# A change to a kernel

A Trainium2 kernel in Tile. Each change is traced through the code before it is run; then its result is given, and at the end why.

## The inputs

From the reference program:

~~~python
D_MODEL = 1024
BATCH = 1
SEQ = 2048
DEPTH = 1
D_MIX = 2 * D_MODEL
D_POOL = D_MIX // 2
D_MLSTM = D_MIX - D_POOL
POOL_WINDOWS = (2, 4, 8, 16)
N_POOL_GROUPS = len(POOL_WINDOWS)
POOL_GROUP_DIM = D_POOL // N_POOL_GROUPS
N_HEADS = 4
HEAD_DIM = D_MLSTM // N_HEADS
QKV_BLOCK = 4
N_QKV_BLOCKS = D_MLSTM // QKV_BLOCK
CONV_WIDTH = 5
CHUNK = 128
N_DIRS = 2
EPS = 1e-6
NEG_INF = -1e30
kernel_name = "hymba_pool_mlstm_bidir_block"
_drawn_inputs = setup_inputs
def setup_inputs(seed: int = 0) -> dict:
    key = jax.random.key(seed)
    ks = jax.random.split(key, 20)
    nrm = jax.random.normal
    f32 = jnp.float32
    x = nrm(ks[0], (BATCH, SEQ, D_MODEL), f32)
    norm_in_g = 1.0 + 0.1 * nrm(ks[1], (DEPTH, D_MODEL), f32)
    w_in = nrm(ks[2], (DEPTH, D_MODEL, 2 * D_MIX), f32) * D_MODEL ** -0.5
    pool_w = nrm(ks[3], (DEPTH, N_POOL_GROUPS, POOL_GROUP_DIM, POOL_GROUP_DIM), f32) * POOL_GROUP_DIM ** -0.5
    pool_scale = 1.0 + 0.1 * nrm(ks[4], (DEPTH, D_POOL), f32)
    conv_w = nrm(ks[5], (DEPTH, CONV_WIDTH, D_MLSTM), f32) * CONV_WIDTH ** -0.5
    conv_b = 0.01 * nrm(ks[6], (DEPTH, D_MLSTM), f32)
    w_q = nrm(ks[7], (DEPTH, N_QKV_BLOCKS, QKV_BLOCK, QKV_BLOCK), f32) * QKV_BLOCK ** -0.5
    w_k = nrm(ks[8], (DEPTH, N_QKV_BLOCKS, QKV_BLOCK, QKV_BLOCK), f32) * QKV_BLOCK ** -0.5
    w_v = nrm(ks[9], (DEPTH, N_QKV_BLOCKS, QKV_BLOCK, QKV_BLOCK), f32) * QKV_BLOCK ** -0.5
    w_gates = nrm(ks[10], (DEPTH, N_DIRS, 3 * D_MLSTM, 2 * N_HEADS), f32) * (3 * D_MLSTM) ** -0.5
    b_i = 0.1 * nrm(ks[11], (DEPTH, N_DIRS, N_HEADS), f32)
    b_f = jnp.linspace(3.0, 6.0, N_HEADS, dtype=f32) + 0.1 * nrm(ks[12], (DEPTH, N_DIRS, N_HEADS), f32)
    b_gates = jnp.concatenate([b_i, b_f], axis=-1)
    mh_norm_w = 1.0 + 0.1 * nrm(ks[13], (DEPTH, D_MLSTM), f32)
    skip_w = 1.0 + 0.1 * nrm(ks[14], (DEPTH, D_MLSTM), f32)
    w_out = nrm(ks[15], (DEPTH, D_MIX, D_MODEL), f32) * D_MIX ** -0.5
    norm_out_g = 1.0 + 0.1 * nrm(ks[16], (D_MODEL,), f32)
    return {"x": x, "norm_in_g": norm_in_g, "w_in": w_in, "pool_w": pool_w, "pool_scale": pool_scale,
            "conv_w": conv_w, "conv_b": conv_b, "w_q": w_q, "w_k": w_k, "w_v": w_v,
            "w_gates": w_gates, "b_gates": b_gates, "mh_norm_w": mh_norm_w, "skip_w": skip_w,
            "w_out": w_out, "norm_out_g": norm_out_g}
def setup_inputs(seed=0):
    import zlib
    import numpy as np
    out = dict(_drawn_inputs(seed))
    spreads = {}
    factors = {'conv_b': 4.176}
    for name, (base, spread) in spreads.items():
        noise = np.random.default_rng([zlib.crc32(name.encode()), seed]).standard_normal(out[name].shape)
        drawn = base * np.exp(spread * noise) if base else spread * noise
        out[name] = __import__('jax').numpy.asarray(drawn.astype(out[name].dtype))
    for name, factor in factors.items():
        out[name] = (out[name] * factor).astype(out[name].dtype)
    return out
~~~

## The kernel

This version passes the check below. Parts that the changes do not touch are left out, as marked.

~~~python
from contextlib import ExitStack
import numpy as np
import concourse.bass as bass
import concourse.tile as tile
from concourse import mybir
from concourse.masks import make_identity
from concourse._compat import with_exitstack
F32 = mybir.dt.float32
F32R = mybir.dt.float32r
AF = mybir.ActivationFunctionType
ALU = mybir.AluOpType
PSUM = bass.MemoryType.PSUM
DRAM = bass.MemoryType.DRAM
P = 128
S = 2048
D = 1024
KT = D // P
NB = 4
BT = S // NB
NH = 4
HD = 256
NC = S // P
E = HD + 2
# ... lines 24 to 27 left out
FIRST = 7 * P
HALO = S // 2 - FIRST + 2
def edge_factors():
    cols = []
    spans = []
    for w in WINDOWS:
        left = (w - 1) // 2
        right = w - 1 - left
# ... lines 36 to 42 left out
def hymba_block(ctx, tc, xT, x, w_in, wpxT, pool_w, bqT, bkT, bvT, bv, w_g, b_g, par, edge, w_out, g_out, out):
    nc = tc.nc
    def open_pool(stack, name, bufs=1, side="left", **kw):
        return stack.enter_context(tc.tile_pool(name=name, bufs=bufs, side=side, reuse_waits="tile", **kw))
    cpool = open_pool(ctx, "cpool")
    dram = ctx.enter_context(tc.tile_pool(name="dram", bufs=1, space=DRAM))
# ... lines 49 to 53 left out
    sz_s = dram.tile([8, P, S], F32, name="sz_s")
# ... lines 55 to 66 left out
    par_sb = cpool.tile([P, 8, 10], F32, name="par_sb")
# ... lines 68 to 72 left out
    ob = open_pool(ctx, "ob", bufs=4)
    pga = ExitStack()
    gap = open_pool(pga, "gap")
    gacc = gap.tile([P, NC, 16], F32, name="gacc")
    bg = gap.tile([P, 16], F32, name="bg")
    def split(src, hi, lo, lo_eng, hi_eng=None):
        if hi_eng is None:
            nc.scalar.copy(hi, src)
        else:
            hi_eng.tensor_copy(hi, src)
        lo_eng.tensor_tensor(lo, src, hi.bitcast(F32), op=ALU.subtract)
    PRODUCTS = ("P1", "P5", "P6", "P2", "P7", "P3", "P4")
    keep = ExitStack()
    kp = open_pool(keep, "kp")
# ... lines 87 to 91 left out
    ap = open_pool(ph1, "ap", side="right")
    psp = open_pool(ph1, "psp", side="right", space=PSUM)
    bstack = {k: ExitStack() for k in reversed(PRODUCTS)}
    bpool = {k: open_pool(stack, f"b{k}", side="right") for k, stack in bstack.items()}
    B, A, raw, sums = {}, {}, {}, {}
    ordered = []
    def pe(ins):
        return tc.keep_in_program_order(ins) if ordered else ins
    def load_raw(u):
# ... lines 101 to 107 stand in the diff
        a11, a12, a21, a22 = w1[:, :4], w1[:, 4:], w2[:, :4], w2[:, 4:]
        x, y, op_ = {"P5": lambda: (a21, a22, ALU.add), "P6": lambda: (sums["P5"], a11, ALU.subtract),
# ... lines 110 to 136 stand in the diff
        if k in ("P1", "P5", "P6"):
            pending.append(lambda: snap(k, ps))
        elif k == "P4":
            pending.append(lambda: put(1, 0, ps, None))
        else:
# ... lines 142 to 149 stand in the diff
            xs[t, kt] = pool.tile([P, BT], F32, name=f"x{t}{kt}")
            nc.sync.dma_start(out=xs[t, kt], in_=xT[2 * p + t][:, kt, :])
    def squares(t, kt):
        sq = ob.tile([P, BT], F32, name="op")
        nc.scalar.activation(sq, xs[t, kt], AF.Square)
        if kt == 0:
            rn[t] = xq[t].tile([P, BT], F32, name=f"rn{t}")
# ... lines 157 to 159 left out
    def norm_sums(pool, t):
        ss = psg.tile([P, 512], F32, name="pg")
        for i in range(4):
            nc.tensor.matmul(ss[:, i:i + 1], lhsT=rn[t][:, i * P:(i + 1) * P], rhs=ones[:, 0:1], start=True, stop=True)
        rs[t] = pool.tile([P, 4], F32, name=f"rs{t}")
        nc.vector.tensor_scalar(rs[t], ss[:, 0:4], 1.0 / D, EPS, op0=ALU.mult, op1=ALU.add)
        nc.gpsimd.tensor_tensor(rs[t], rs[t], mhalf, op=ALU.pow)
    def norm_spread(t):
        rb = psg.tile([P, BT], F32, name="pg")
        for i in range(4):
            nc.tensor.matmul(rb[:, i * P:(i + 1) * P], lhsT=rs[t][:, i:i + 1].to_broadcast([P, P]), rhs=ident,
                             start=True, stop=True)
        nc.scalar.copy(rn[t], rb)
# ... lines 173 to 227 stand in the diff
    def load_maps(p, i):
        mv = mvs[i] = hwp.tile([P, 2, 16 + P], F32, name="mv", bufs=4)
        if p:
# ... lines 231 to 233 left out
        for name, src in (("k", bkT), ("v", bvT)):
            t[name] = hwp.tile([P, P], F32, name=f"bl{name}")
            nc.sync.dma_start(out=t[name], in_=src[i])
        wq = t["q"] = hwp.tile([P, P + 48], F32, name="blq")
# ... lines 238 to 240 left out
    def make_maps(i):
        mv, t = mvs[i], small.pop(i)
# ... lines 243 to 246 left out
        nc.tensor.matmul(pg[:, P + 16:P + 32], lhsT=t["v"], rhs=wq[:, P + 32:], start=True, stop=True)
        nc.scalar.copy(mv[:, 0, :16], pg[:, P:P + 16])
        nc.scalar.mul(mv[:, 0, 16:], pg[:, :P], HD ** -0.5)
# ... lines 250 to 256 stand in the diff
        else:
# ... lines 258 to 268 stand in the diff
    def conv_silu(p, i, a, n):
        c, m = cs[i, a], n * P
        nc.scalar.activation(c[:, :m], c[:, :m], AF.Silu, bias=par_sb[:, i, 5:6])
        nc.sync.dma_start(out=cT_s[i][:, a:a + m], in_=c[:, :m])
    def headwise(p, i, a, n, v):
        h, half, j = i // 2, i % 2, a // P
        src, off, dst = (mxs[i], at(p, a), v_s) if v else (cs.pop((i, a)), 0, kk_s)
        w = P + 2 if v and half else P
        st = sp.tile([P, 4, 16 + P + 2], F32, name="tokst", bufs=3)
        if w > P:
            nc.gpsimd.memset(st[:, :, 16 + P:17 + P], 1.0)
            nc.gpsimd.memset(st[:, :, 17 + P:], 0.0)
        for e2 in range(0, n, 2):
            m = min(2, n - e2)
            ps = psk.tile([P, 2, 16 + P], F32, name="hw")
            for e in range(m):
                o = off + (e2 + e) * P
                nc.tensor.matmul(ps[:, e, :], lhsT=src[:, o:o + P], rhs=mvs[i][:, v], start=True, stop=True)
            nc.scalar.copy(st[:, e2:e2 + m, :16 + P], ps[:, :m])
        gb = gacc[:, j:j + n, :]
        nc.gpsimd.tensor_tensor(gb, gb, st[:, :n, :16], op=ALU.add)
        nc.sync.dma_start(out=dst[h][:, j:j + n, half * P:half * P + w], in_=st[:, :n, 16:16 + w])
        if not v:
            toks[i, a] = st
    def keys_across(p, i, a, n):
        kk = toks.pop((i, a))
# ... lines 295 to 301 stand in the diff
    def put_mx(p, u):
        def put(e, t, ps, other):
            i = 2 * u[1] + e
# ... lines 305 to 307 left out
            a = at(p, p * S // 2 + t * BT)
            dst = mxs[i][:, a:a + BT]
            if other is None:
                nc.scalar.copy(dst, ps)
            else:
                nc.vector.tensor_tensor(dst, ps, other, op=ALU.add)
            if p == 0 and t == 1:
                nc.sync.dma_start(out=mt_s[i], in_=mxs[i][:, FIRST:])
        made = set()
        return put
    def put_z(p, u):
        def put(e, t, ps, other):
# ... lines 320 to 336 stand in the diff
                nc.gpsimd.memset(ux[:, W16 + S // 2:], 0.0)
                nc.gpsimd.tensor_copy(sz[:, :W8], szt[:, i])
            else:
                nc.gpsimd.memset(ux[:, W8:W16], 0.0)
        def put(e, t, ps, other):
            if not got:
                begin()
            ux, sz = got
            if e == 0:
# ... lines 346 to 354 stand in the diff
        i = u[1]
        g = i // 2
        win = WINDOWS[g]
        left = (win - 1) // 2
        if p == 0:
            nc.gpsimd.tensor_copy(uxt[:, i], ux[:, S // 2:S // 2 + W16])
            nc.gpsimd.tensor_copy(szt[:, i], sz[:, S // 2:S // 2 + W8])
        n_out = S // 2 + (W8 if p else -W8)
        xv = ux[:, :n_out + 2 * W8] if p else ux[:, W8:W8 + n_out + 2 * W8]
        sv = sz[:, :n_out] if p else sz[:, W8:W8 + n_out]
        tot, span, n = xv, n_out + 2 * W8, 1
# ... lines 366 to 372 stand in the diff
        o = W8 - left
        e0, nl, e1, nr = SPANS[g]
        if p:
            nc.vector.tensor_tensor(tot[:, o + n_out - nr:o + n_out], tot[:, o + n_out - nr:o + n_out],
                                    ed[:, e1:e1 + nr], op=ALU.mult)
        elif nl:
            nc.vector.tensor_tensor(tot[:, o:o + nl], tot[:, o:o + nl], ed[:, e0:e0 + nl], op=ALU.mult)
        nc.vector.scalar_tensor_tensor(xv[:, W8:W8 + n_out], in0=tot[:, o:o + n_out], scalar=1.0 / win,
                                       in1=xv[:, W8:W8 + n_out], op0=ALU.mult, op1=ALU.subtract)
        yield
        nc.vector.scalar_tensor_tensor(sv, in0=xv[:, W8:W8 + n_out], scalar=par_sb[:, i, 6:7], in1=sv,
                                       op0=ALU.mult, op1=ALU.mult)
        a = S // 2 - W8 if p else 0
        nc.sync.dma_start(out=yp_s[i][:, a:a + n_out], in_=sv)
    def gate_rows(gp):
# ... lines 388 to 397 left out
        nc.vector.scalar_tensor_tensor(e, in0=fx2, scalar=-1.0, in1=fx2, op0=ALU.mult, op1=ALU.max)
        nc.scalar.activation(e, e, AF.Exp, scale=-1.0)
# ... lines 400 to 402 left out
        nc.vector.tensor_tensor(z, z, e, op=ALU.mult)
        z2 = gp.tile([P, P], F32, name="z2")
        nc.vector.tensor_tensor(z2, z, z, op=ALU.mult)
        yield
        acc = gp.tile([P, P], F32, name="acc")
        nc.vector.tensor_scalar(acc, z2, 1.0 / 17, 1.0 / 15, op0=ALU.mult, op1=ALU.add)
# ... lines 409 to 414 stand in the diff
        lf = gp.tile([P, NC, 8], F32, name="lf")
        nc.vector.scalar_tensor_tensor(lf.rearrange("p a b -> p (a b)"), in0=acc, scalar=-2.0, in1=fx2,
                                       op0=ALU.mult, op1=ALU.add)
        yield
        lfr = gp.tile([P, 2, NC, 4], F32, name="lfr")
        lir = gp.tile([P, 2, NC, 4], F32, name="lir")
        nc.vector.tensor_copy(lfr[:, 0], lf[:, :, 0:4])
        nc.vector.tensor_copy(lir[:, 0], gacc[:, :, 0:4])
# ... lines 423 to 429 stand in the diff
        pb = psg.tile([P, 512], F32, name="pg")
        nc.tensor.matmul(pb[:, :64], lhsT=le, rhs=lfr2[:, :64], start=True, stop=True)
        nc.tensor.matmul(pb[:, 64:P], lhsT=ge, rhs=lfr2[:, 64:], start=True, stop=True)
        b_tok = gp.tile([P, P], F32, name="b_tok")
        nc.vector.tensor_copy(b_tok, pb[:, :P])
        nc.vector.tensor_tensor(a_tok, lir2, b_tok, op=ALU.subtract)
        yield
# ... lines 437 to 441 left out
        for n in (1, 2, 4, 8, 16, 32, 64):
            g2 = gp.tile([P, P], F32, name="g2", bufs=2)
            nc.vector.tensor_copy(g2, gT)
# ... lines 445 to 450 stand in the diff
        yield
        pr = psg.tile([P, 512], F32, name="pg")
        nc.tensor.matmul(pr[:, 0:1], lhsT=lfr2, rhs=ones[:, 0:1], start=True, stop=True)
# ... lines 454 to 456 left out
        yield
# ... lines 458 to 461 left out
        yield
        mrow = gp.tile([1, 2, NC + 1, 4], F32, name="mrow")
        nc.vector.memset(mrow, 0.0)
        la4 = rows[:, 0].rearrange("p (d s h) -> p d s h", d=2, s=NC)
        ll4 = rows[:, 1].rearrange("p (d s h) -> p d s h", d=2, s=NC)
        glr = gp.tile([1, 2, NC, 4], F32, name="glr")
# ... lines 468 to 473 stand in the diff
        decr = gp.tile([1, 2, NC, 4], F32, name="decr")
        nc.vector.tensor_tensor(decr, mpr, glr, op=ALU.subtract)
        flat = lambda t: t.rearrange("p a b c -> p (a b c)")
        nc.scalar.activation(flat(decr), flat(decr), AF.Exp)
        yield
# ... lines 479 to 485 left out
        yield
        ngl = gp.tile([P, 1], F32, name="ngl")
        nc.vector.tensor_scalar(ngl, mg[:, 1:2], -1.0, None, op0=ALU.mult)
# ... lines 489 to 492 left out
        nc.scalar.activation(wr, gm, AF.Exp, scale=-1.0, bias=mg[:, 0:1])
# ... lines 494 to 496 left out
        yield
# ... lines 498 to 501 left out
        nc.scalar.activation(em_tok, em_tok, AF.Exp, scale=-1.0)
        nc.vector.tensor_copy(ws_tok, pr[:, 2 * P:3 * P])
    events = {}
    def at_slot(g, where, what, *args):
        events.setdefault((g, where), []).append(lambda: what(*args))
    def run_events(g, where):
# ... lines 508 to 547 stand in the diff
    def fold_steps(n):
        for _ in range(n):
            next(folds, None)
    def start_gates():
        nonlocal psg
        pmp.close()
        left["g"] = ExitStack()
        gates["pool"] = open_pool(left["g"], "gp")
        psg = open_pool(left["g"], "psq", bufs=2, space=PSUM)
        gates["rows"] = gate_rows(gates["pool"])
    def gate_step():
        if "rows" in gates and next(gates["rows"], "end") == "end":
# ... lines 560 to 667 stand in the diff
    pga.close()
    cbp = open_pool(ctx, "cbp", bufs=16)
    wst = open_pool(ctx, "wst", bufs=3)
    psu = open_pool(ctx, "psu", space=PSUM)
# ... lines 672 to 681 stand in the diff
        t["kw"] = t["pool"].tile([P, HD], F32, name="kw")
        nc.scalar.activation(t["kw"], t["k"], AF.Copy, scale=ws_tok[:, t["r"]:t["r"] + 1])
    def update(t, prev, pool, name, bufs):
        ps = psu.tile([P, 2, 512], F32, name="upd")
        for m in range(2):
            ms = slice(m * P, (m + 1) * P)
            pe(nc.tensor.matmul(ps[:, m, :E], lhsT=t["kw"][:, ms], rhs=t["v"], start=True, stop=True))
        new = pool.tile([P, 2, E], F32, name=name, bufs=bufs)
        if prev is None:
            nc.vector.tensor_copy(new, ps[:, :, :E])
        else:
            r = t["r"]
            nc.vector.scalar_tensor_tensor(new, in0=prev, scalar=dec_bc[:, r:r + 1], in1=ps[:, :, :E],
                                           op0=ALU.mult, op1=ALU.add)
        return new
    cb, bkv = {}, {}
    def backward(h, j):
        cb[h, j - 1] = update(bkv.pop((h, j)), cb.get((h, j)), cbp, "cb", 16)
    op = go = None
# ... lines 701 to 712 stand in the diff
            backward(*f)
            if firsts and firsts[0] in bkv:
                weigh_keys(bkv[firsts[0]])
    weights, wo, chores = {}, {}, []
    def load_out(half, n, queue=nc.sync):
        staged = []
        def load(kt):
            k0 = half * D + kt * P
            staged.append(wst.tile([P, 512], F32, name="wost"))
            queue.dma_start(out=staged[-1], in_=w_out[k0:k0 + P, n * 512:(n + 1) * 512])
        def parts(kt):
            hi = wo[n].tile([P, 512], F32R, name=f"woh{kt}{n}")
            lo = wo[n].tile([P, 512], F32R, name=f"wol{kt}{n}")
            split(staged[kt], hi, lo, nc.vector)
            weights[half, n].append((hi, lo))
        weights[half, n] = []
        for i in range(10):
            if i < 8:
                chores.append(lambda kt=i: load(kt))
            if i > 1:
                chores.append(lambda kt=i - 2: parts(kt))
    ys = {}
    def load_y(half, j):
        js = slice(j * P, (j + 1) * P)
        y = yp.tile([P, 8, P], F32, name="y", bufs=1)
# ... lines 738 to 740 left out
        def part(k):
            ks = slice(k * 2, k * 2 + 2)
# ... lines 743 to 748 left out
    def out_product(y, half, n, o, nxt, last):
        yh, yl = finish_y(y)
        ps = pso.tile([P, 512], F32, name="po")
        for kt in range(8):
            while len(weights[half, n]) <= kt:
                chores.pop(0)()
            hi, lo = weights[half, n][kt]
# ... lines 756 to 770 left out
    def fillers():
        first = [(0, 0), (0, 1), (1, 0), (1, 1)]
        tiles = [(n, j) for j in range(2, NC - 2) for n in range(2)]
        last = [(n, j + NC - 2) for n, j in first]
        pooled = [(0, *p) for p in first + tiles + last]
        pieces = pooled + [(1, *p) for p in first + [(n, j) for j in range(2, NC) for n in range(2)]]
# ... lines 777 to 782 left out
        for i, (half, n, j) in enumerate(pieces):
# ... lines 784 to 790 left out
            nxt = keys[i + 1:i + (3 if keys[i + 1:i + 2] == keys[i:i + 1] else 2)]
# ... lines 792 to 819 left out
        for _ in range(n):
            if not next(parcels, None):
                break
    held = {}
    def load_step(h, j):
# ... lines 825 to 828 left out
                held[name] = fp.tile([P, 2, 2 * P], F32, name=name, bufs=2 if name == "kkT" else 3)
                nc.sync.dma_start(out=held[name], in_=src[hs, :, ts].rearrange("a p t -> p a t"))
        tj = slice((j % 2) * P, (j % 2 + 1) * P)
        kkT, cT, sz = (held[name][:, :, tj] for name in ("kkT", "cT", "sz"))
# ... lines 833 to 856 left out
            pe(nc.tensor.matmul(sT[:, :P], lhsT=a["kkT"][:, m, :], rhs=a["cT"][:, m, :], start=(m == 0),
                                stop=(m == 1)))
# ... lines 859 to 912 left out
        a["py"] = pss.tile([P, 2, P], F32, name="py")
        for m in range(2):
            pe(nc.tensor.transpose(a["py"][:, m, :], a["hh"][:, m * P:(m + 1) * P], ident))
# ... lines 916 to 927 left out
        eng.tensor_tensor(yt, yt, a["sz"], op=ALU.mult)
# ... lines 929 to 935 left out
    live = {}
    def get(s):
        return live.get(s) if 0 <= s < steps else None
    def behind(s):
        h, j = divmod(s, NC)
        return (h + 1, NC - j) if 0 <= h and h + 1 < NH and j else None
    ordered.append(True)
    yp = fp = None
    def room(k):
        nonlocal yp, fp
        if k == 1:
            wo[0] = open_pool(ctx, "wo0")
            load_out(0, 0, nc.scalar)
        elif k == 3:
            yp = open_pool(ctx, "yp", bufs=2)
            ys[0, 0] = load_y(0, 0)
        elif k == 5:
            fp = open_pool(ctx, "fp", bufs=3)
            live[0] = load_step(0, 0)
            live[1] = load_step(0, 1)
        for _ in range(6):
            if chores:
                chores.pop(0)()
# ... lines 959 to 976 stand in the diff
    ph1.close()
    tp = open_pool(ctx, "tp", bufs=2)
    wo[1] = open_pool(ctx, "wo1")
    pb = ExitStack()
    bp = open_pool(pb, "bp", bufs=2, side="right")
    psn = open_pool(ctx, "psn", space=PSUM)
    pss = open_pool(ctx, "pss", space=PSUM)
    V, G = nc.vector, nc.gpsimd
    order = (
        ("store", 3, V), ("denominators_2", 1), ("ratio_0", 1),
# ... lines 987 to 990 left out
        ("exponentials", -1), ("weigh", -2, G), ("normalise_0", 1), ("weigh_scores", -1), ("fill_rest", 0),
# ... lines 992 to 994 left out
    pieces = dict(
# ... lines 996 to 998 left out
        transposes=transpose_step, join=join, store=store_step)
    for n, piece in (("denominators", denominators), ("moments", moments), ("normalise", normalise)):
        pieces.update({f"{n}_{k}": lambda t, *e, k=k, piece=piece: piece(t, k, *e) for k in range(4)})
    backs = dict(back_keys=weigh_keys)
    def run(span):
# ... lines 1004 to 1068 left out
def kernel(**inputs):
# ... lines 1070 to 1072 left out
    arrays, args = {}, []
    for name, a in _layout(**{k: np.asarray(v) for k, v in inputs.items()}).items():
        a = np.ascontiguousarray(a)
        arrays[f"in_{name}"] = a
        args.append(nc.dram_tensor(f"in_{name}", a.shape, mybir.dt.from_np(a.dtype), kind="ExternalInput").ap())
# ... lines 1078 to 1082 left out
~~~

## The check

Each version is built for the chip and then run in the instruction-level simulator with its race detector on. The run must end, and the outputs must be finite and agree with the reference within bounds. A version can fail by a data race, a semaphore race, a deadlock, NaN or inf, wrong values, a read of memory that it has not written, or a refusal by the build. The simulator fills memory that was never written with NaN and refuses most reads of bytes that still belong to an earlier tile. Tile gives a tile its slot at its first write; tiles of one tag take their slots in the order in which the code first writes them, while other ready work may be reordered; a deadlock over slots is found when the kernel is built.

## Change 1, to the kernel above

~~~diff
--- before.py
+++ after.py
@@ -101,7 +101,7 @@
         kind, i = u
         n = {"m": 16, "z": 24}.get(kind)
         for e, t in enumerate((wp_s[i], w_in[8 + i]) if n is None else (w_in[n + 2 * i], w_in[n + 1 + 2 * i])):
-            raw[u, e] = ap.tile([P, KT, P], F32, name=f"w{e}")
+            raw[u, e] = ap.tile([P, KT, P], F32, name=f"w{e}", bufs=2)
             nc.sync.dma_start(out=raw[u, e], in_=t)
     def sum_a(u, k):
         w1, w2 = raw[u, 0], raw[u, 1]
@@ -110,27 +110,32 @@
                      "P7": lambda: (a11, a21, ALU.subtract), "P3": lambda: (a12, sums["P6"], ALU.subtract)}[k]()
         sums[k] = ap.tile([P, 4, P], F32, name="sum", bufs=3)
         nc.gpsimd.tensor_tensor(sums[k], x, y, op=op_)
-    def prepare_a(u, k):
+    def high_a(u, k):
         v = {"P1": raw[u, 0][:, :4], "P2": raw[u, 0][:, 4:], "P4": raw[u, 1][:, 4:]}
-        hi = ap.tile([P, 4, P], F32R, name=f"ah{k}")
-        lo = ap.tile([P, 4, P], F32R, name=f"al{k}")
-        split(v[k] if k in v else sums[k], hi, lo, nc.vector)
-        A[k] = (hi, lo)
-    banks, snaps, pending = {}, {}, []
+        v = v[k] if k in v else sums[k]
+        hi = ap.tile([P, 4, P], F32R, name="ah", bufs=4)
+        nc.scalar.copy(hi, v)
+        A[u, k] = (hi, v)
+    def low_a(u, k):
+        hi, v = A[u, k]
+        lo = ap.tile([P, 4, P], F32R, name="al", bufs=4)
+        nc.vector.tensor_tensor(lo, v, hi.bitcast(F32), op=ALU.subtract)
+        A[u, k] = (hi, lo)
+    banks, snaps, pending, late = {}, {}, [], []
     def snap(name, ps):
         snaps[name] = ap.tile([P, BT], F32, name=name)
         nc.scalar.copy(snaps[name], ps)
-    def product(k, put, middle):
+    def product(u, k, put, between):
         if k == "P1":
             banks["y"] = psp.tile([P, BT], F32, name="psy", bufs=2)
         bank = "x" if k == "P2" else "z" if k in ("P5", "P3") else "y"
         if k in ("P5", "P2"):
             banks[bank] = psp.tile([P, BT], F32, name=f"ps{bank}")
         ps, first = banks[bank], k in ("P1", "P5", "P2")
-        (ah, al), (bh, bl) = A.pop(k), B[k]
+        (ah, al), (bh, bl) = A.pop((u, k)), B[k]
         for q in range(4):
-            if q == 2:
-                middle()
+            if q:
+                between(q)
             for n, (l, r) in enumerate(((ah, bh), (ah, bl), (al, bh))):
                 pe(nc.tensor.matmul(ps, lhsT=l[:, q, :], rhs=r[:, q, :], start=(first and q == 0 and n == 0),
                                     stop=(q == 3 and n == 2), skip_group_check=not first))
@@ -142,8 +147,12 @@
             e, t, other = {"P2": (0, 0, "P1"), "P7": (1, 1, "P5"), "P3": (0, 1, "P6")}[k]
             pending.append(lambda: put(e, t, ps, snaps[other]))
     def read_banks():
+        last = late[:]
+        late.clear()
         while pending:
             pending.pop(0)()
+        for what in last:
+            what()
     xs, rn, rs, xq = {}, {}, {}, {}
     def load_x(pool, p, t):
         for kt in range(KT):
@@ -173,55 +182,68 @@
     def scale_x(t, kt):
         nc.vector.scalar_tensor_tensor(xs[t, kt], in0=xs[t, kt], scalar=par_sb[:, kt, 9:10], in1=rn[t], op0=ALU.mult,
                                        op1=ALU.mult)
-    def prepare_b(k):
+    def block(k, q):
+        return xs[{"P7": 1, "P3": 1}.get(k, 0), q + (4 if k in ("P2", "P3", "P4") else 0)]
+    def sum_b(k, eng):
+        for q in range(4):
+            x11, x12, x21, x22 = xs[0, q], xs[1, q], xs[0, 4 + q], xs[1, 4 + q]
+            x, y = {"P5": (x12, x11), "P6": (x22, x11), "P7": (x22, x12), "P4": (x21, x11)}[k]
+            eng.tensor_tensor(block(k, q), x, y, op=ALU.subtract)
+    def high_b(k):
         hi = bpool[k].tile([P, 4, BT], F32R, name=f"bh{k}")
         lo = bpool[k].tile([P, 4, BT], F32R, name=f"bl{k}")
         for q in range(4):
-            x11, x12, x21, x22 = xs[0, q], xs[1, q], xs[0, 4 + q], xs[1, 4 + q]
-            v = {"P1": x11, "P5": x11, "P6": x11, "P2": x21, "P7": x12, "P3": x22, "P4": x21}[k]
-            if k in ("P5", "P6", "P7", "P4"):
-                x, y = {"P5": (x12, x11), "P6": (x22, x11), "P7": (x22, x12), "P4": (x21, x11)}[k]
-                (nc.vector if k in ("P5", "P6") else nc.gpsimd).tensor_tensor(v, x, y, op=ALU.subtract)
-            split(v, hi[:, q], lo[:, q], nc.vector)
+            nc.scalar.copy(hi[:, q], block(k, q))
         B[k] = (hi, lo)
-    plan = [("m", i) for i in range(4)] + [("z", 0)] + [("p", i) for i in range(8)] + [("z", i) for i in range(1, 4)]
+    def low_b(k):
+        hi, lo = B[k]
+        for q in range(4):
+            nc.vector.tensor_tensor(lo[:, q], block(k, q), hi[:, q].bitcast(F32), op=ALU.subtract)
+    plan = [("m", 0), ("z", 0), ("m", 1), ("z", 1), ("m", 2), ("m", 3), *(("p", i) for i in range(8)), ("z", 2), ("z", 3)]
     pmp = ExitStack()
     psk = open_pool(pmp, "psk", bufs=3, space=PSUM)
     psg = open_pool(pmp, "psg", space=PSUM)
-    def fold(g):
-        pwh = fop.tile([P, 2, HD], F32R, name="pwh")
-        pwl = fop.tile([P, 2, HD], F32R, name="pwl")
-        for ct in range(2):
-            pw = fop.tile([P, HD], F32, name="wt", bufs=3)
-            nc.sync.dma_start(out=pw, in_=pool_w[g][:, ct, :])
-            split(pw, pwh[:, ct, :], pwl[:, ct, :], nc.gpsimd)
-        wts = {}
-        def load(kt):
-            wts[kt] = fop.tile([P, 2, P], F32, name="wt", bufs=3)
-            nc.sync.dma_start(out=wts[kt], in_=wpxT[g][:, :, kt * P:(kt + 1) * P])
-        def parts(kt):
-            wh = fop.tile([P, 2, P], F32R, name="wh", bufs=2)
+    def fold():
+        pws, wts, whs, pss_ = {}, {}, {}, {}
+        pieces = [(g, kt) for g in range(4) for kt in range(KT)]
+        def load(g, kt):
+            if kt == 0:
+                pw = fop.tile([P, 2, HD], F32, name="pw")
+                nc.sync.dma_start(out=pw, in_=pool_w[g])
+                pws[g] = pw
+            wts[g, kt] = fop.tile([P, 2, P], F32, name="wt", bufs=4)
+            nc.sync.dma_start(out=wts[g, kt], in_=wpxT[g][:, :, kt * P:(kt + 1) * P])
+        def high(g, kt):
+            wh = fop.tile([P, 2, P], F32R, name="wh", bufs=3)
             wl = fop.tile([P, 2, P], F32R, name="wlf", bufs=2)
-            split(wts.pop(kt), wh, wl, nc.gpsimd)
-            return wh, wl
-        load(0)
-        load(1)
-        nxt = parts(0)
-        yield
-        for kt in range(KT):
-            wh, wl = nxt
-            if kt + 2 < KT:
-                load(kt + 2)
-            if kt + 1 < KT:
-                nxt = parts(kt + 1)
-            ps = psk.tile([P, 2, P], F32, name="hw")
+            nc.scalar.copy(wh, wts[g, kt])
+            whs[g, kt] = wh, wl
+            if kt == 0:
+                pwh = fop.tile([P, 2, HD], F32R, name="pwh")
+                pwl = fop.tile([P, 2, HD], F32R, name="pwl")
+                pws[g] = pws[g], pwh, pwl
+        def low(g, kt):
+            wh, wl = whs[g, kt]
+            nc.gpsimd.tensor_tensor(wl, wts.pop((g, kt)), wh.bitcast(F32), op=ALU.subtract)
+            if kt == 0:
+                pw, pwh, pwl = pws[g]
+                split(pw, pwh, pwl, nc.gpsimd)
+        def multiply(g, kt):
+            wh, wl = whs.pop((g, kt))
+            _, pwh, pwl = pws[g]
+            ps = pss_[g, kt] = psk.tile([P, 2, P], F32, name="hw")
             for ct in range(2):
                 for n, (l, r) in enumerate(((wh, pwh), (wh, pwl), (wl, pwh))):
                     nc.tensor.matmul(ps, lhsT=l[:, ct, :], rhs=r[:, ct, :], start=(ct == 0 and n == 0),
                                      stop=(ct == 1 and n == 2))
+        def store(g, kt):
             st = fop.tile([P, 2, P], F32, name="st")
-            nc.scalar.copy(st, ps)
+            nc.scalar.copy(st, pss_.pop((g, kt)))
             nc.scalar.dma_start(out=wp_s[2 * g:2 * g + 2, :, kt, :].rearrange("c p n -> p c n"), in_=st)
+        for t in range(-3, len(pieces) + 1):
+            for lag, what in ((-3, load), (1, store), (0, multiply), (-1, low), (-2, high)):
+                if 0 <= t - lag < len(pieces):
+                    what(*pieces[t - lag])
             yield
     mvs, mxs, cs, small, toks = {}, {}, {}, {}, {}
     mxp = sp = hwp = zp = None
@@ -250,7 +272,7 @@
         nc.scalar.copy(mv[:, 1, :16], pg[:, P + 16:P + 32])
         nc.sync.dma_start(out=mv_s[i], in_=mv)
     def new_mx(p, i):
-        mx = mxs[i] = mxp.tile([P, (HALO if p else 2) + S // 2 + (2 if p else 0)], F32, name="mx", bufs=3)
+        mx = mxs[i] = mxp.tile([P, (HALO if p else 2) + S // 2 + (2 if p else 0)], F32, name="mx", bufs=4)
         if p:
             nc.sync.dma_start(out=mx[:, :HALO], in_=mt_s[i])
             nc.gpsimd.memset(mx[:, HALO + S // 2:], 0.0)
@@ -258,11 +280,12 @@
             nc.gpsimd.memset(mx[:, :2], 0.0)
     def at(p, t):
         return t - FIRST + 2 if p else t + 2
+    def conv_first(p, i, a, n):
+        m, o = n * P, at(p, a) - 2
+        c = cs[i, a] = sp.tile([P, 4 * P], F32, name="c", bufs=2)
+        nc.scalar.activation(c[:, :m], mxs[i][:, o:o + m], AF.Copy, scale=par_sb[:, i, 0:1])
     def conv(p, i, a, n):
-        mx, m = mxs[i], n * P
-        c = cs[i, a] = sp.tile([P, 4 * P], F32, name="c", bufs=3)
-        o = at(p, a) - 2
-        nc.vector.tensor_scalar(c[:, :m], mx[:, o:o + m], par_sb[:, i, 0:1], None, op0=ALU.mult)
+        mx, m, c, o = mxs[i], n * P, cs[i, a], at(p, a) - 2
         for t in range(1, 5):
             nc.vector.scalar_tensor_tensor(c[:, :m], in0=mx[:, o + t:o + t + m], scalar=par_sb[:, i, t:t + 1],
                                            in1=c[:, :m], op0=ALU.mult, op1=ALU.add)
@@ -295,7 +318,7 @@
         ps = psk.tile([P, BT], F32, name="hw")
         for e in range(n):
             nc.tensor.transpose(ps[:, e * P:(e + 1) * P], kk[:, e, 16:16 + P], ident)
-        kkT = sp.tile([P, BT], F32, name="kkTb", bufs=2)
+        kkT = sp.tile([P, BT], F32, name="kkTb", bufs=1)
         nc.scalar.copy(kkT[:, :n * P], ps[:, :n * P])
         nc.sync.dma_start(out=kkT_s[i][:, a:a + n * P], in_=kkT[:, :n * P])
     CHUNKS = (((0, 4), (4 * P, 3)), tuple((FIRST + 3 * n * P, 3) for n in range(3)))
@@ -320,17 +343,19 @@
             sz = ob.tile([P, BT], F32, name="op")
             if other is not None:
                 nc.vector.tensor_tensor(sz, ps, other, op=ALU.add)
-            nc.scalar.activation(sz, ps if other is None else sz, AF.Silu)
             a = p * S // 2 + t * BT
-            nc.scalar.dma_start(out=sz_s[2 * u[1] + e][:, a:a + BT], in_=sz)
+            def rest():
+                nc.scalar.activation(sz, ps if other is None else sz, AF.Silu)
+                nc.sync.dma_start(out=sz_s[2 * u[1] + e][:, a:a + BT], in_=sz)
+            rest() if other is None else late.append(rest)
         return put
     W16, W8 = 16, 8
     def put_p(p, u):
         i = u[1]
         got = []
         def begin():
-            ux = zp.tile([P, W16 + S // 2 + W8], F32, name="ux")
-            sz = zp.tile([P, W8 + S // 2], F32, name="sz")
+            ux = zp.tile([P, W16 + S // 2 + W8], F32, name="ux", bufs=1)
+            sz = zp.tile([P, W8 + S // 2], F32, name="sz", bufs=1)
             got.extend((ux, sz))
             if p:
                 nc.gpsimd.tensor_copy(ux[:, :W16], uxt[:, i])
@@ -346,9 +371,11 @@
                 nc.vector.tensor_tensor(ux[:, W16 + t * BT:W16 + (t + 1) * BT], ps, other, op=ALU.add)
             else:
                 dst = sz[:, W8 + t * BT:W8 + (t + 1) * BT]
-                if other is not None:
+                if other is None:
+                    nc.scalar.activation(dst, ps, AF.Silu)
+                else:
                     nc.vector.tensor_tensor(dst, ps, other, op=ALU.add)
-                nc.scalar.activation(dst, ps if other is None else dst, AF.Silu)
+                    late.append(lambda: nc.scalar.activation(dst, dst, AF.Silu))
         return put, got
     def pool(p, u, got):
         ux, sz = got
@@ -366,7 +393,7 @@
         while n < win:
             span -= n
             nxt = zp.tile([P, S // 2 + 3 * W8], F32, name="win")
-            (nc.gpsimd if n < 4 else nc.vector).tensor_tensor(nxt[:, :span], tot[:, :span], tot[:, n:n + span],
+            (nc.gpsimd if n < (2, 4, 2, 2)[g] else nc.vector).tensor_tensor(nxt[:, :span], tot[:, :span], tot[:, n:n + span],
                                                               op=ALU.add)
             tot, n = nxt, 2 * n
             yield
@@ -409,6 +436,8 @@
         for n in (13, 11, 9, 7, 5, 3, 1):
             nc.vector.tensor_tensor(acc, acc, z2, op=ALU.mult)
             nc.vector.tensor_scalar(acc, acc, 1.0 / n, None, op0=ALU.add)
+            if n == 7:
+                yield
         yield
         nc.vector.tensor_tensor(acc, acc, z, op=ALU.mult)
         nc.vector.tensor_scalar(fx2, fx2, 0.0, None, op0=ALU.min)
@@ -423,7 +452,8 @@
         for j in range(NC):
             nc.vector.tensor_copy(lfr[:, 1, NC - 1 - j, :], lf[:, j, 4:8])
             nc.gpsimd.tensor_copy(lir[:, 1, NC - 1 - j, :], gacc[:, j, 4:8])
-        yield
+            if j % 5 == 4:
+                yield
         lfr2 = lfr.rearrange("p a b c -> p (a b c)")
         lir2 = lir.rearrange("p a b c -> p (a b c)")
         yield
@@ -445,6 +475,8 @@
             nc.vector.tensor_tensor(g2[:64, n:], gT[:64, n:], gT[:64, :P - n], op=ALU.max)
             nc.vector.tensor_tensor(g2[64:, :P - n], gT[64:, :P - n], gT[64:, n:], op=ALU.max)
             gT = g2
+            if n in (2, 16):
+                yield
         yield
         la = gp.tile([P, 1], F32, name="la")
         nc.vector.reduce_max(la, aT, axis=mybir.AxisListType.X)
@@ -468,6 +500,8 @@
         for s in range(NC):
             nc.vector.tensor_tensor(glr[:, :, s, :], mrow[:, :, s, :], la4[:, :, s, :], op=ALU.max)
             nc.vector.tensor_tensor(mrow[:, :, s + 1, :], glr[:, :, s, :], ll4[:, :, s, :], op=ALU.add)
+            if s % 6 == 5:
+                yield
         yield
         mpr = gp.tile([1, 2, NC, 4], F32, name="mpr")
         nc.vector.tensor_copy(mpr, mrow[:, :, :NC, :])
@@ -508,40 +542,47 @@
         for e in events.pop((g, where), ()):
             e()
     SLOTS, UNITS = len(PRODUCTS), len(plan)
-    SUMS = {3: "P5", 4: "P6", 5: "P7", 6: "P3"}
-    NEXT = {3: ("P1",), 4: ("P5",), 5: ("P6", "P2"), 6: ("P7",)}
-    OWN = {0: "P3", 1: "P4"}
+    LAST = 10
     puts = {}
+    def order(U):
+        return ("P1", "P2", "P5", "P6", "P7", "P3", "P4") if U == 0 else PRODUCTS
+    def weights_of(g, what, *ks):
+        U, k = divmod(g, SLOTS)
+        if U < 2 * UNITS:
+            k = order(U)[k]
+            if not ks or k in ks:
+                what(plan[U % UNITS], k)
+    def begin_a(g):
+        weights_of(g, sum_a, "P5", "P6", "P7", "P3")
     def slot(g):
         U, k = divmod(g, SLOTS)
         p, n = divmod(U, UNITS)
-        u, nxt = plan[n], plan[(n + 1) % UNITS] if U + 1 < 2 * UNITS else None
+        u = plan[n]
         run_events(g, "top")
         if k == 0:
             puts[U] = (put_mx if u[0] == "m" else put_z)(p, u) if u[0] != "p" else pooled[p, n][0]
+        if k == 5 and U + 2 < 2 * UNITS:
+            load_raw(plan[(n + 2) % UNITS])
+        begin_a(g + 4)
         read_banks()
-        if k in OWN:
-            prepare_a(u, OWN[k])
-        if nxt and k == 1:
-            load_raw(nxt)
-        if nxt and k in SUMS:
-            sum_a(nxt, SUMS[k])
-            for x in NEXT[k]:
-                prepare_a(nxt, x)
+        weights_of(g + 2, low_a)
+        weights_of(g + 3, high_a)
         run_events(g, "pre")
-        product(PRODUCTS[k], puts[U], lambda: run_events(g, "mid"))
+        product(u, order(U)[k], puts[U], lambda q: run_events(g, q))
+        if U == 0 and order(U)[k] == "P2":
+            events.setdefault((4, "pre"), []).insert(0, pending.pop())
         run_events(g, "end")
     left = {}
     def open_m(p):
         nonlocal mxp, sp, hwp
         pm = left["m"] = ExitStack()
-        hwp = open_pool(pm, "hwp", bufs=2, side="right")
+        hwp = open_pool(pm, "hwp", bufs=2)
         mxp = open_pool(pm, "mxp")
         sp = open_pool(pm, "sp")
     def open_z():
         nonlocal zp
         left["z"] = ExitStack()
-        zp = open_pool(left["z"], "pp", bufs=2)
+        zp = open_pool(left["z"], "pp", bufs=2, side="right")
     def open_x(t):
         left["x", t] = ExitStack()
         xq[t] = open_pool(left["x", t], f"xq{t}")
@@ -560,108 +601,120 @@
             del gates["rows"]
             left["g"].close()
     gates, pooled = {}, {}
+    BEGIN = (tuple(7 + 7 * n // 2 for n in range(16)), tuple(7 + 7 * n // 3 for n in range(24)))
     for p in range(2):
         G = p * UNITS * SLOTS
-        for n in range(4):
-            g = G + (n + 1) * SLOTS
-            chunks = [(i, *c) for i in (2 * n, 2 * n + 1) for c in CHUNKS[p]]
-            for s, c in zip(range(6) if p else (0, 1, 3, 5), chunks):
-                at_slot(g + s, "pre", conv, p, *c)
-                at_slot(g + s + 1, "pre", conv_silu, p, *c)
-                at_slot(g + s + 2, "mid", headwise, p, *c, 0)
-                at_slot(g + s + 2, "end", headwise, p, *c, 1)
-                at_slot(g + s + 3, "mid", keys_across, p, *c)
+        ms = [n for n, u in enumerate(plan) if u[0] == "m"]
+        chunks = [(i, *c) for i in range(8) for c in CHUNKS[p]]
+        for s, c in zip(BEGIN[p], chunks):
+            at_slot(G + s, "pre", conv_first, p, *c)
+            at_slot(G + s + 1, "pre", conv, p, *c)
+            at_slot(G + s + 2, "pre", conv_silu, p, *c)
+            at_slot(G + s + 3, 2, headwise, p, *c, 0)
+            at_slot(G + s + 4, 2, headwise, p, *c, 1)
+            at_slot(G + s + 5, 2, keys_across, p, *c)
+        for n, unit in enumerate(ms):
             for e in range(2):
-                at_slot(g - SLOTS + 4 + e, "pre", load_maps, p, 2 * n + e)
+                at_slot(G + unit * SLOTS + 4 + e, "pre", load_maps, p, 2 * n + e)
                 if p == 0:
-                    at_slot(g - 1 + e, "end", make_maps, 2 * n + e)
+                    at_slot(G + unit * SLOTS + 6 + e, "end", make_maps, 2 * n + e)
         at_slot(G + 4, "top", open_m, p)
-        g = G + 5 * SLOTS + 2
+        g = G + BEGIN[p][-1] + 7
         at_slot(g, "top", lambda: left["m"].close())
         if p == 0:
-            at_slot(g, "top", lambda: fos.close())
             at_slot(g, "top", open_x, 0)
-        at_slot(g, "top", open_z)
-        if p:
+        else:
             at_slot(g, "top", start_gates)
-            for s in range(24):
+            for s in range(27):
                 at_slot(g + s, "end", gate_step)
-        for n in range(5, 13):
-            pooled[p, n] = put_p(p, plan[n])
-            steps_ = pool(p, plan[n], pooled[p, n][1])
-            for s in range(6):
-                at_slot(G + (n + 1) * SLOTS + s, "pre", next, steps_, None)
+        at_slot(G + 6 * SLOTS + 4, "top", open_z)
+        for n, u in enumerate(plan):
+            if u[0] == "p":
+                pooled[p, n] = put_p(p, u)
+                steps_ = pool(p, u, pooled[p, n][1])
+                for s, calls in enumerate(((1, 0, 1, 1), (2, 0, 1, 1), (1, 1, 2, 1), (1, 1, 2, 2))[u[1] // 2]):
+                    for _ in range(calls):
+                        at_slot(G + (n + 1) * SLOTS + s, "pre", next, steps_, None)
         if p == 0:
-            at_slot(G + 13 * SLOTS + 6, "top", lambda: left["z"].close())
+            at_slot(G + 14 * SLOTS + 4, "top", lambda: left["z"].close())
     E0 = UNITS * SLOTS
     at_slot(E0 - 42, "pre", lambda: load_x(xq[0], 1, 0))
+    at_slot(E0 - 20, "top", open_x, 1)
+    at_slot(E0 - 20, "pre", lambda: load_x(xq[1], 1, 1))
     for kt in range(KT):
-        at_slot(E0 - 35 + kt // 2, "pre", squares, 0, kt)
-        at_slot(E0 - 30 + kt // 2, "pre", scale_x, 0, kt)
-        at_slot(E0 - 12 + kt // 2, "pre", squares, 1, kt)
-        at_slot(E0 - 7 + kt // 4, "pre", scale_x, 1, kt)
-    at_slot(E0 - 31, "mid", lambda: norm_sums(xq[0], 0))
-    at_slot(E0 - 31, "end", norm_spread, 0)
-    at_slot(E0 - 15, "top", open_x, 1)
-    at_slot(E0 - 15, "pre", lambda: load_x(xq[1], 1, 1))
-    at_slot(E0 - 9, "end", lambda: norm_sums(xq[1], 1))
-    at_slot(E0 - 8, "end", norm_spread, 1)
-    for k, s in zip(PRODUCTS, (1, 3, 4, 5, 7, 9, 10)):
-        at_slot(E0 - 7 + s, "pre", prepare_b, k)
+        at_slot(E0 - 38 + kt, "pre", squares, 0, kt)
+        at_slot(E0 - 28 + kt, "pre", scale_x, 0, kt)
+        at_slot(E0 - 16 + kt // 2, "pre", squares, 1, kt)
+        at_slot(E0 - 10 + kt // 2, "pre", scale_x, 1, kt)
+    at_slot(E0 - 30, 2, lambda: norm_sums(xq[0], 0))
+    at_slot(E0 - 30, "end", norm_spread, 0)
+    at_slot(E0 - 12, 2, lambda: norm_sums(xq[1], 1))
+    at_slot(E0 - 12, "end", norm_spread, 1)
+    V, G = nc.vector, nc.gpsimd
+    for s, what, *args in ((-6, high_b, "P1"), (-5, low_b, "P1"), (-5, sum_b, "P5", V), (-4, high_b, "P5"),
+                           (-3, low_b, "P5"), (-3, sum_b, "P6", V), (-2, high_b, "P6"), (-1, low_b, "P6"),
+                           (-2, sum_b, "P7", G), (-1, high_b, "P2"), (0, low_b, "P2"), (0, high_b, "P7"),
+                           (1, low_b, "P7"), (1, sum_b, "P4", G), (1, high_b, "P3"), (2, low_b, "P3"),
+                           (2, high_b, "P4"), (3, low_b, "P4")):
+        at_slot(E0 + s, "pre", what, *args)
     def close_x():
         left["x", 1].close()
         left["x", 0].close()
     events[E0 + 4, "top"].insert(0, close_x)
     events[4, "top"].insert(0, close_x)
     fos = ExitStack()
-    fop = open_pool(fos, "fop")
-    folds = (None for g in range(4) for _ in fold(g))
-    for s in range(6):
-        at_slot(s, "end", fold_steps, 2)
-    for s in (7, 8, 12, 13, 14, 15, 19, 20):
-        at_slot(s, "end", fold_steps, 2)
+    fop = open_pool(fos, "fop", side="right")
+    folds = fold()
+    events[4, "top"].insert(0, lambda: (fold_steps(40), fos.close()))
     warm = psg.tile([P, 512], F32, name="pg")
     for i in range(11):
         nc.tensor.matmul(warm[:, :P], lhsT=ones, rhs=ones, start=True, stop=True)
     schedule = tc.manual_schedule(engines={ENG.PE, ENG.DVE, ENG.Activation, ENG.Pool})
     with schedule:
-        fold_steps(1)
         open_x(0)
         open_x(1)
         load_x(xq[0], 0, 0)
         load_raw(plan[0])
+        fold_steps(3)
         load_x(xq[1], 0, 1)
         for kt in range(KT):
             squares(0, kt)
-            fold_steps(1)
         norm_sums(xq[0], 0)
+        fold_steps(1)
         norm_spread(0)
-        prepare_a(plan[0], "P1")
-        for k in ("P5", "P6", "P7"):
-            sum_a(plan[0], k)
+        for g in range(4):
+            begin_a(g)
+        weights_of(0, high_a)
+        weights_of(1, high_a)
         for kt in range(4):
             scale_x(0, kt)
-        prepare_b("P1")
+        high_b("P1")
+        weights_of(0, low_a)
+        low_b("P1")
+        for kt in range(4, KT):
+            scale_x(0, kt)
+        high_b("P2")
+        weights_of(1, low_a)
+        low_b("P2")
+        fold_steps(2)
+        weights_of(2, high_a)
         for kt in range(KT):
             squares(1, kt)
-        norm_sums(xq[1], 1)
-        norm_spread(1)
-        fold_steps(2)
-        for kt in range(4):
-            scale_x(1, kt)
-        for k in ("P5", "P6", "P2", "P7"):
-            prepare_a(plan[0], k)
-        sum_a(plan[0], "P3")
-        for s, what in enumerate((("P5",), ("P6",), ("P2", "P7"), ("P3", "P4"))):
-            if s == 0:
-                rest = [lambda kt=kt, t=t: scale_x(t, kt) for kt in range(4, KT) for t in range(2)]
-            for k in what:
-                at_slot(s, "pre", prepare_b, k)
-        for e in reversed(rest):
-            events[0, "pre"].insert(1, e)
+        at_slot(1, "pre", lambda: norm_sums(xq[1], 1))
+        at_slot(1, "end", norm_spread, 1)
+        at_slot(1, "end", fold_steps, 6)
+        at_slot(1, "end", load_raw, plan[1])
+        for s, what, *args in (*((2, scale_x, 1, kt) for kt in range(4)), (2, fold_steps, 2), (2, sum_b, "P5", V),
+                               (2, high_b, "P5"), (2, low_b, "P5"), *((2, scale_x, 1, kt) for kt in range(4, KT)),
+                               (2, sum_b, "P7", G), (2, sum_b, "P6", V), (2, high_b, "P6"), (2, low_b, "P6"),
+                               (2, sum_b, "P4", G), (2, high_b, "P7"), (2, low_b, "P7"),
+                               (3, high_b, "P3"), (3, low_b, "P3"), (3, high_b, "P4"), (3, low_b, "P4")):
+            at_slot(s, "pre", what, *args)
+        at_slot(2, "end", fold_steps, 6)
+        at_slot(3, "end", fold_steps, 6)
         nc.sync.dma_start(out=bg, in_=b_g.partition_broadcast(P))
         nc.gpsimd.tensor_copy(gacc, bg[:, None, :].broadcast_to([P, NC, 16]))
-        for g in range(2 * E0 - 15):
+        for g in range(2 * E0 - LAST):
             slot(g)
     left["z"].close()
     keep.close()
@@ -672,10 +725,10 @@
     pso = open_pool(ctx, "pso", bufs=2, space=PSUM)
     def row(d, j, h):
         return j * 4 + h if d == 0 else 64 + (NC - 1 - j) * 4 + h
-    def load_kv(pool, d, h, j):
-        k = pool.tile([P, HD], F32, name="kk", bufs=2)
+    def load_kv(pool, d, h, j, more=0):
+        k = pool.tile([P, HD], F32, name="kk", bufs=2 + more)
         nc.sync.dma_start(out=k, in_=kk_s[h][:, j, :])
-        v = pool.tile([P, E], F32, name="v", bufs=3)
+        v = pool.tile([P, E], F32, name="v", bufs=3 + more)
         nc.sync.dma_start(out=v, in_=v_s[h][:, j, :])
         return dict(k=k, v=v, r=row(d, j, h), pool=pool)
     def weigh_keys(t):
@@ -701,12 +754,12 @@
     firsts = [(0, j) for j in range(NC - 1, 0, -1)]
     pb = ExitStack()
     bp = open_pool(pb, "bz", bufs=2, side="right")
-    for f in firsts[:2]:
-        bkv[f] = load_kv(bp, 1, *f)
+    for f in firsts[:4]:
+        bkv[f] = load_kv(bp, 1, *f, 2)
     def next_backward():
         if firsts:
-            if len(firsts) > 2:
-                bkv[firsts[2]] = load_kv(bp, 1, *firsts[2])
+            if len(firsts) > 4:
+                bkv[firsts[4]] = load_kv(bp, 1, *firsts[4], 2)
             f = firsts.pop(0)
             if "kw" not in bkv[f]:
                 weigh_keys(bkv[f])
@@ -959,18 +1012,17 @@
         if k == 4:
             finish_y(ys[0, 0])
     with tc.manual_schedule(engines={ENG.PE, ENG.DVE, ENG.Activation, ENG.Pool}):
-        for g in range(2 * E0 - 15, 2 * E0):
+        for g in range(2 * E0 - LAST, 2 * E0 - LAST + 4):
+            for where in ("pre", 1, 2, 3):
+                at_slot(g, where, next_backward)
+        for g in range(2 * E0 - LAST, 2 * E0):
             k = g - (2 * E0 - SLOTS)
             if k < 0:
                 slot(g)
-                next_backward()
-                next_backward()
                 continue
+            slot(g)
             if k == 0:
-                while firsts:
-                    next_backward()
                 pb.close()
-            slot(g)
             bstack[PRODUCTS[k]].close()
             room(k)
         read_banks()
~~~

### Trace

1. Hunks in order.
- `load_raw`: `w0`/`w1` go from one slot to 2 each.
- `prepare_a` splits into `high_a`/`low_a`, with tags `ah` and `al` at bufs=4. `product` takes `u` and `between(q)`. A `late` list is added.
- `prepare_b` splits into `block`, `sum_b`, `high_b` and `low_b`. `plan` is reordered and `fold` is rewritten as one pipeline.
- `mx` goes 3→4, `c` 3→2, `kkTb` 2→1. `conv_first` runs on ScalarE.
- `put_z`/`put_p` defer Silu. `ux` and `sz` go to bufs=1.
- `gate_rows` gets more yields.
- `slot` and the event table are rebuilt. `hwp` moves to the left, `pp` and `fop` to the right.
- `load_kv` is deeper, and the backward steps run between matmuls.

2. Does a weight slot come round while still needed? Slot g does `begin_a(g + 4)`, `low_a` for g+2, `high_a` for g+3, then `product`. `ah` holds g..g+3, which is 4. `al` holds g..g+2. For `sum` (3 slots) in a steady unit, P3 at slot 1 takes P5's slot, and P5's low was issued at slot -1. The next P5 at slot 4 takes P6's slot, last read by P3's sum at slot 1. Closed.

3. `raw` for U+2 is loaded at k=5. The last read of U's pair is P4's `low_a` at slot 4. Unit 1 is loaded at `(1, "end")` and first read at slot 4. Closed.

4. Unit 0 runs P1, P2, P5, P6, and so on. Banks are y, x, z, y, so each first product still opens its own bank. P2's put is moved by `events.setdefault((4, "pre"), []).insert(0, pending.pop())` to slot 4, after `open_m` at its top. `snaps["P1"]` is rewritten only at slot 8. Closed.

5. The B blocks are updated in place. At E0: low P1 and then sum P5 at -5; low P5 and then sum P6 at -3; sum P7 at -2, after P5's sum has read x12; low P2 at 0 and sum P4 at 1; low P4 at 3; `close_x` at 4. Old B[P1] is last used at E0-7 and rewritten at E0-6. In unit 0, P2 is split before sum P4 overwrites x21. Closed.

6. Is a deferred Silu lost or late? `last = late[:]` is copied before the pending puts, so an entry runs one slot later. P7's Silu is put at slot 5 and runs at slot 6, before `pool` at slot 7. The last z unit's P3 entry is queued at 2*E0-1 and run by the final `read_banks()`. P4 does its Silu directly. Closed.

7. `ux` with one slot: the next `begin` comes at slot 4 of the following unit. The generator needs log2(win)+2 calls: 3, 4, 5, 6. The tuples (1,0,1,1), (2,0,1,1), (1,1,2,1), (1,1,2,2) sum to 3, 4, 5, 6, all by slot 3. Closed.

8. `mx` with 4 slots, p=0: i=4 is made at slot 32 and i=0 is last read at 14. i=7 is made at 40 and i=3 is last read at 35. For p=1, i=3 ends by 36. `c` in p=1 starts at 7, 9, 11, 14; the third start, 11, follows the first chunk's read at 10. `tokst`'s fourth tile comes at s+6 and the first is read at s+5. Closed.

9. `fold`: iteration t loads t+3, stores t-1, multiplies t, then does low t+1 and high t+2. `wt` holds at most 3 of 4. New `pwh` bytes come in `low` after the last multiply of the previous group. `fold_steps(40)` covers the 36 steps before `fos.close()`. Closed.

10. Backward: events at four slots give 16 calls for 15 pairs, and `pb.close()` follows slot k=0. Banks: psp 4, psu 2, pso 2, which is 8. `order` is rebound to a tuple only after the last `slot`. Closed.

11. Do the pools still fit? `open_z` is now at G+46, while `left["m"].close()` is at G+66 (p=0) and G+67 (p=1: 60+7). Formerly m was closed before z opened. Bytes per partition at G+46..67 for p=1:
- B: 7 × 2 × 8192 = 114688.
- `ap`: w 16384, sum 6144, ah 8192, al 8192, snaps 6144 = 45056.
- `pp`: ux 4192, sz 4128, win 8384 = 16704.
- `hwp`: mv 4608, blk and blv 2048, blq 1408 = 8064.
- `mxp`: 1156 × 4 = 4624, padded to 4640, × 4 = 18560.
- `sp`: 4096 + 7008 + 2048 = 13152.
- `ob`: 8192. `gap`: 1024 + 64 = 1088.
The sum is 225504. The Trainium skill gives 224 KiB active per partition, 229376, so 3872 remain for `cpool` and `kp`.

12. What must `cpool` and `kp` hold? Their definitions are partly left out, so the sizes follow from use. `par_sb` is 320. `ident` and `ones` serve as 128-wide operands: 1024. `ws_tok` and `dec_bc` are indexed by r up to 127, and with `em_tok` make 1536. `a_tok` is not made in the printed gate lines around its first write and is probably also persistent: 512. `uxt` (8 × 16) and `szt` (8 × 8) add 768. `mhalf` and `ed` add about 160. That is 4320, over 3872 by 448, before `le` and `ge` (1024 more if persistent).

13. Does the same accounting admit the old code? Its opening peak: B 114688, `ap` 49152, two x pools 36928, fop 12288, `ob` 8192, `gap` 1088 = 222336. With 4320 to 5344 more it is at most 227680, which fits 229376. It does not fit the skill's ≈208 KiB, so the descriptor scratch seems not to be deducted here. The new opening peak has the same total: `ap` is 4096 smaller and fop 4096 larger. The m-and-z overlap is about 3 KiB higher than any peak in that comparison. In p=0 `mx` is 4128 padded, 2048 less in all, so p=0 fits on these figures and p=1 is the place at risk.

14. Weighing: ordering, slot turnover and banks close. The only open place is the coexistence of `left["m"]` and `pp` in the second pass. On the derived sizes it passes the partition's end by 0.5 to 1.5 KiB, though part of the total rests on lines left out. The trimmed `c`, `kkTb`, `ux` and `sz` show space was counted, which keeps a pass possible. The forecast is a refusal by the build for lack of space; failing that, a pass.

Verdict before the run: the build refuses it (chance of passing: 48 in 100).

### Result

The version passed the check. It also gave the right result on a Trainium2 chip.

## Why change 1 passed

A near version deadlocked:

~~~text
DeadlockException: Deadlock detected!
Tile w0_2459 (needed by I-2460, InstDMACopy from kernel.py::105) is waiting for a slot of tag 'w0' (without tag= or offset=, a tile's tag is its name) of pool 'ap' (bufs=2); all of that tag's slots are held by w0_1960, w0_2212.
Tile mx_2218 (needed by I-2219, InstMemset from kernel.py::280) is waiting for a slot of tag 'mx' (without tag= or offset=, a tile's tag is its name) of pool 'mxp' (bufs=3); all of that tag's slots are held by mx_1915, mx_1966, mx_2169.
[cut]
~~~

From that version to this one:

~~~diff
--- before.py
+++ after.py
@@ -273,5 +273,5 @@
         nc.sync.dma_start(out=mv_s[i], in_=mv)
     def new_mx(p, i):
-        mx = mxs[i] = mxp.tile([P, (HALO if p else 2) + S // 2 + (2 if p else 0)], F32, name="mx", bufs=3)
+        mx = mxs[i] = mxp.tile([P, (HALO if p else 2) + S // 2 + (2 if p else 0)], F32, name="mx", bufs=4)
         if p:
             nc.sync.dma_start(out=mx[:, :HALO], in_=mt_s[i])
@@ -283,5 +283,5 @@
     def conv_first(p, i, a, n):
         m, o = n * P, at(p, a) - 2
-        c = cs[i, a] = sp.tile([P, 4 * P], F32, name="c", bufs=3)
+        c = cs[i, a] = sp.tile([P, 4 * P], F32, name="c", bufs=2)
         nc.scalar.activation(c[:, :m], mxs[i][:, o:o + m], AF.Copy, scale=par_sb[:, i, 0:1])
     def conv(p, i, a, n):
@@ -319,5 +319,5 @@
         for e in range(n):
             nc.tensor.transpose(ps[:, e * P:(e + 1) * P], kk[:, e, 16:16 + P], ident)
-        kkT = sp.tile([P, BT], F32, name="kkTb", bufs=2)
+        kkT = sp.tile([P, BT], F32, name="kkTb", bufs=1)
         nc.scalar.copy(kkT[:, :n * P], ps[:, :n * P])
         nc.sync.dma_start(out=kkT_s[i][:, a:a + n * P], in_=kkT[:, :n * P])
~~~

The riskiest place is tag `mx`, because plan units 4 and 5 are now both `m`, while `BEGIN[0] = 7 + 7 * n // 2` paces the readers at one channel tile per seven slots.

In the first pass tiles 4 and 5 are first written at slots 32 and 33, and 6 and 7 at 39 and 40. Tile 4's chunks begin at 35 and 38, so its last reader, the `headwise` with v=1, is issued at slot 42. With three slots, tile 7 needs tile 4's at 40: the put blocks, and PE, whose P4 matmuls at 41 write the bank that the put must first read, does not reach the `headwise` that would free it. With `bufs=4` it takes tile 3's, last read at 35. The second pass works likewise (36 against 40).

The near version's message fits: `mx_2218` waits on `mx_1915`, `mx_1966`, `mx_2169`, most likely tiles 7, 4, 5 and 6. The `w0` ids beside them, 1960 and 2212, fit the `load_raw` calls of slots 33 and 40; `w0_2459` waits downstream.

The old kernel was safe with three: its readers began in the very next unit, tile 2n being read by slot 7(n+1)+4 at the latest and tile 2n+3 made at 7(n+1)+5.

What decides is that here `tc.manual_schedule` keeps PE, DVE, Activation and Pool in the written order, so that tile 4's last reader at 42 stays behind work that waits for the put at 40; that a tile takes its slot at its first write is stated under "The check", and the code and the message bear both out.

The trace in hindsight. Steps 11 and 12 went wrong. Step 11 counts `blk`, `blv` and `blq` (3456 bytes) in the second pass, where `load_maps` meets its `if p:` branch and no `make_maps` is scheduled; lines 231 to 233 are left out, but these tiles are almost certainly not made there. Without them its total is 222048, and the first pass's overlap, 223456, is the larger one. Step 12 turned the 3872 bytes left after step 11 into an overrun by adding guessed residents: `a_tok` "is probably also persistent", and separate 512-byte tiles were assumed for others. The pass shows that the sum, the limit or both were mistaken; with step 11 so corrected, even 4320 to 5344 bytes of residents stay within 229376 in both passes.

Step 13 already had the better reading. Its old opening sum, 222336, only bounds the hidden remainder at 7040 (the step missed that the old first pass from slot 4, with `fop` still open beside the `m` pools, reaches 223104, which leaves 6272), so it neither requires nor shows an overflow; nothing printed supported ranking a refusal first. It also showed that 208 KiB was not the working limit, a difference from the SBUF page's usable figure.

Step 8 reached the real danger and closed it correctly: "i=7 is made at 40 and i=3 is last read at 35". It did not try the old count of three, where tile 4 is read at 42; that would have shown the fourth slot to be necessary, with the cuts to `c` and `kkTb` (4096 bytes) nearly paying for its 4640.

To carry over. When units that fill a tag are moved next to each other while their readers keep a fixed pace, compare each tile's first write with the last read of the tile `bufs` places earlier. Do not forecast a space refusal from a margin smaller than the guessed part of the total.
